# A change to a kernel

A Trainium2 kernel in Tile. Each change is traced through the code before it is run; then its result is given, and at the end why.

## The inputs

From the reference program:

~~~python
D_MODEL = 1024
BATCH = 1
SEQ = 2048
DEPTH = 1
A_HEADS = 8
A_HEAD_DIM = 64
A_WIDTH = A_HEADS * A_HEAD_DIM
DECAY_LORA = 64
ICLR_LORA = 64
DECAY_SCALE = 0.6065306597
GN_EPS = 64e-5
B_HEADS = 8
QK_NOPE_DIM = 64
QK_ROPE_DIM = 32
V_HEAD_DIM = 64
Q_LORA_RANK = 256
KV_LORA_RANK = 128
B_WIDTH = B_HEADS * V_HEAD_DIM
ROPE_THETA = 10000.0
Q_BLOCK = 128
NORM_EPS = 1e-6
N_BRANCHES = 2
SHIFT_COLS = 3 * A_WIDTH + DECAY_LORA + ICLR_LORA
IN_COLS = SHIFT_COLS + A_WIDTH + Q_LORA_RANK + KV_LORA_RANK + QK_ROPE_DIM + B_WIDTH + N_BRANCHES * D_MODEL
kernel_name = 'hybrid_rwkv7_mla_gated_block'
_drawn_inputs = setup_inputs
def setup_inputs(seed: int = 0) -> dict:
    key = jax.random.key(seed)
    ks = jax.random.split(key, 24)
    n = lambda i, shape, s=1.0: s * jax.random.normal(ks[i], shape, jnp.float32)
    x = n(0, (BATCH, SEQ, D_MODEL))
    positions = (jnp.arange(SEQ, dtype=jnp.int32)[None, :]
                 + jax.random.randint(ks[1], (BATCH, 1), 0, 1024, dtype=jnp.int32))
    return {
        'x': x,
        'positions': positions,
        'g_pre': 1.0 + n(2, (D_MODEL,), 0.05),
        'w_in': n(3, (D_MODEL, IN_COLS), D_MODEL ** -0.5),
        'b_gate': n(4, (N_BRANCHES * D_MODEL,), 0.01),
        'mu_shift': jax.random.uniform(ks[5], (SHIFT_COLS,), jnp.float32),
        'w0': n(6, (A_WIDTH,), 0.5),
        'w_decay_up': n(7, (DECAY_LORA, A_WIDTH), 0.1),
        'a0': n(8, (A_WIDTH,), 0.5),
        'w_iclr_up': n(9, (ICLR_LORA, A_WIDTH), 0.5 * ICLR_LORA ** -0.5),
        'k_k': 0.85 + n(10, (A_WIDTH,), 0.05),
        'k_a': 1.0 + n(11, (A_WIDTH,), 0.05),
        'r_k': n(12, (A_HEADS, A_HEAD_DIM), 0.1),
        'gn_gain': 1.0 + n(13, (A_WIDTH,), 0.05),
        'gn_bias': n(14, (A_WIDTH,), 0.01),
        'w_out_a': n(15, (A_WIDTH, D_MODEL), A_WIDTH ** -0.5),
        'g_q': 1.0 + n(16, (Q_LORA_RANK,), 0.05),
        'w_uq': n(17, (Q_LORA_RANK, B_HEADS * (QK_NOPE_DIM + QK_ROPE_DIM)), Q_LORA_RANK ** -0.5),
        'g_kv': 1.0 + n(18, (KV_LORA_RANK,), 0.05),
        'w_ukv': n(19, (KV_LORA_RANK, B_HEADS * (QK_NOPE_DIM + V_HEAD_DIM)), KV_LORA_RANK ** -0.5),
        'w_out_b': n(20, (B_WIDTH, D_MODEL), B_WIDTH ** -0.5),
        'w_o': n(21, (D_MODEL, D_MODEL), D_MODEL ** -0.5),
        'g_post': 1.0 + n(22, (D_MODEL,), 0.05),
    }
def setup_inputs(seed=0):
    import zlib
    import numpy as np
    out = dict(_drawn_inputs(seed))
    spreads = {}
    factors = {'b_gate': 8.0,
     'k_k': 48.352,
     'gn_bias': 64.0,
     'g_q': 8.0,
     'g_kv': 8.0,
     'w0': 3.061,
     'w_decay_up': 6.136,
     'w_iclr_up': 2.937,
     'k_a': 8.0,
     'r_k': 2.729,
     'gn_gain': 8.0}
    for name, (base, spread) in spreads.items():
        noise = np.random.default_rng([zlib.crc32(name.encode()), seed]).standard_normal(out[name].shape)
        drawn = base * np.exp(spread * noise) if base else spread * noise
        out[name] = __import__('jax').numpy.asarray(drawn.astype(out[name].dtype))
    for name, factor in factors.items():
        out[name] = (out[name] * factor).astype(out[name].dtype)
    return out
~~~

## The kernel

This version passes the check below. Parts that the changes do not touch are left out, as marked.

~~~python
import math
from contextlib import ExitStack
import concourse.bass as bass
import concourse.tile as tile
from concourse import mybir
from concourse.masks import make_identity
from concourse._compat import with_exitstack
F32 = mybir.dt.float32
F32R = mybir.dt.float32r
I32 = mybir.dt.int32
BF16 = mybir.dt.bfloat16
AF = mybir.ActivationFunctionType
ALU = mybir.AluOpType
AX = mybir.AxisListType
PSUM = bass.MemoryType.PSUM
DRAM = bass.MemoryType.DRAM
P = 128
D = 1024
KC = D // P
HD = 64
NP = 4
# ... lines 22 to 24 left out
C_FEAT, C_ZA, C_CQ, C_CKV, C_KPE, C_ZB, C_G = 0, 1664, 2176, 2432, 2560, 2592, 3104
# ... lines 26 to 33 left out
def f32(ap):
    return ap.bitcast(F32)
# ... lines 36 to 38 left out
def hybrid_layer(ctx, tc, x, positions, g_pre, w_in, b_gate, mu_shift, w0, w_decay_up, a0, w_iclr_up, k_k, k_a,
                 r_k, gn_gain, gn_bias, w_out_a, g_q, w_uq, g_kv, w_ukv, w_out_b, w_o, g_post, out):
    nc = tc.nc
    V, A, G, PE = nc.vector, nc.scalar, nc.gpsimd, nc.tensor
    T = x.shape[0]
    NS = T // 512
    NT = T // P
    cp = ctx.enter_context(tc.tile_pool(name="cp", bufs=1))
# ... lines 47 to 49 left out
    st = ExitStack()
    sb = st.enter_context(tc.tile_pool(name="p1", bufs=1, reuse_waits="tile"))
    pp = st.enter_context(tc.tile_pool(name="p1s", bufs=1, reuse_waits="tile", space=PSUM))
    pst = ExitStack()
    sa = pst.enter_context(tc.tile_pool(name="p1a", bufs=1, reuse_waits="tile"))
    ppa = pst.enter_context(tc.tile_pool(name="p1as", bufs=1, reuse_waits="tile", space=PSUM))
    est = ExitStack()
    se = est.enter_context(tc.tile_pool(name="p1e", bufs=1, reuse_waits="tile", side="right"))
    x0 = []
    for i, (pool, tag, bufs) in enumerate(((sa, "xt", 2), (sa, "xt", 2), (sb, "AR", 2), (se, "Qg", 1))):
# ... lines 60 to 73 left out
        G.affine_select(out=mask[r * HD:(r + 1) * HD, 0:HD], in_=mask[r * HD:(r + 1) * HD, 0:HD],
                        pattern=[[1, HD]], compare_op=ALU.is_gt, fill=0.0, base=0, channel_multiplier=-1)
        G.affine_select(out=mask[r * HD:(r + 1) * HD, HD:P], in_=mask[r * HD:(r + 1) * HD, HD:P],
                        pattern=[[1, HD]], compare_op=ALU.is_ge, fill=0.0, base=0, channel_multiplier=-1)
    osel = cp.tile([P, NS, HD], F32, name="osel")
# ... lines 79 to 114 left out
        G.affine_select(out=nbias, in_=nbias, pattern=[[0, 1]], compare_op=ALU.not_equal, fill=EPS, base=-r,
                        channel_multiplier=1)
# ... lines 117 to 119 left out
        G.affine_select(out=losgn[32 * r:32 * r + 32], in_=losgn[32 * r:32 * r + 32], pattern=[[0, 1]],
                        compare_op=ALU.is_ge, fill=0.0, base=-16, channel_multiplier=1)
# ... lines 122 to 150 left out
    def dtile(name, shape, dt=F32):
        return dr.tile(shape, dt, name=name)
# ... lines 153 to 155 left out
    d_kr = dtile("d_kr", [32, 2, T], F32R)
    d_ya = {(p, s): dtile(f"d_ya{p}_{s}", [P, 512]) for p in range(NP) for s in range(NS)}
    d_ob = {(p, s): dtile(f"d_ob{p}_{s}", [P, 512]) for p in range(NP) for s in range(NS)}
# ... lines 159 to 161 left out
    d_x = {(s, k): dtile(f"d_x{s}_{k}", [P, 4, 512]) for s in range(NS - 1) for k in range(4)}
    d_zg = {(s, i): dtile(f"d_zg{s}_{i}", [P, 512]) for s, n in ((NS - 1, 24), (NS - 2, 18)) for i in range(n)}
    d_lat = {(i, s): dtile(f"d_lat{i}_{s}", [P, 512]) for i in range(3) for s in range(NS)}
    def make_xT(pool, psp, ptag, pbufs, s, g_rep, Xs):
        XH, XL = Xs
        for i in range(4):
# ... lines 168 to 177 left out
            if s:
                G.tensor_scalar(ss, ss, 1.0 / D, EPS, op0=ALU.mult, op1=ALU.add)
                G.tensor_tensor(rstd, ss, mhalf[:, 0:1], op=ALU.pow)
            else:
                V.tensor_scalar(ss, ss, 1.0 / D, EPS, op0=ALU.mult, op1=ALU.add)
                A.activation(ss, ss, AF.Sqrt)
                V.reciprocal(rstd, ss)
            V.scalar_tensor_tensor(xt, xt, rstd, g_rep, op0=ALU.mult, op1=ALU.mult)
            for k in range(2):
                pt = psp.tile([P, 512], F32, name="xps", tag=ptag, bufs=pbufs)
                for c in range(4):
                    PE.transpose(pt[:, c * P:(c + 1) * P], xt[:, (4 * k + c) * P:(4 * k + c + 1) * P], ident)
                pv = pt.rearrange("p (c t) -> p c t", c=4)
                hi = XH[:, 4 * k:4 * k + 4, i * P:(i + 1) * P]
                A.copy(hi, pv)
                V.tensor_tensor(XL[:, 4 * k:4 * k + 4, i * P:(i + 1) * P], pv, f32(hi), op=ALU.subtract)
        if s < NS - 1:
            for k in range(4):
                nc.sync.dma_start(d_x[s, k], f32(Xs[k // 2][:, k % 2 * 4:k % 2 * 4 + 4, :]))
    def load_xT(Xs, s):
        for k in range(4):
            G.dma_start(Xs[k // 2][:, k % 2 * 4:k % 2 * 4 + 4, :], d_x[s, k])
# ... lines 200 to 224 stand in the diff
            t = slice(i * 512 // cut, (i + 1) * 512 // cut)
            mm3(ps[:, t], [(w[c], (XH[:, c, t], XL[:, c, t])) for c in range(KC)])
    with st:
        lora = []
        for nm, wsrc, base in (("wd", w_decay_up, 0), ("wa", w_iclr_up, 64)):
            raw = sa.tile([P, 512], F32, name="lraw", tag="fsh", bufs=2)
            for r in range(2):
                nc.sync.dma_start(raw[r * HD:(r + 1) * HD, :], wsrc)
            w1 = se.tile([P, 512], F32R, name=f"{nm}1", bufs=1)
            w2 = se.tile([P, 512], F32R, name=f"{nm}2", bufs=1)
            G.tensor_copy(w1, raw)
            G.memset(f32(w2), 0.0)
            G.tensor_tensor(w2[base:base + HD, :], raw[base:base + HD, :], f32(w1[base:base + HD, :]),
                            op=ALU.subtract)
            lora.append((w1, w2))
# ... lines 240 to 246 left out
        def shift(ps, j):
            mf = sa.tile([P, 512], F32, name="mf", tag="mf", bufs=2)
            A.mul(mf, ps, col("mu", j))
            f = sa.tile([P, 512], F32, name="fsh", tag="fsh", bufs=2)
            V.scalar_tensor_tensor(f[:, 1:512], ps[:, 1:512], dcol(OMU, j), mf[:, 0:511], op0=ALU.mult, op1=ALU.add)
# ... lines 252 to 259 stand in the diff
        def rope_tables():
            W = [P, NT, 16]
            posi = se.tile([P, NT], I32, name="posi", tag="Qg", bufs=1)
            nc.sync.dma_start(posi, positions.rearrange("(t p) -> p t", p=P), allow_slow_non_contiguous=True)
# ... lines 264 to 272 left out
            for k, step in enumerate((65536.0, 64.0)):
                pt = se.tile(W, F32, name=f"part{k}", tag="rf", bufs=2)
                m = MAGIC * step
                V.tensor_scalar(pt, rest, m, m, op0=ALU.add, op1=ALU.subtract)
                nr = se.tile(W, F32, name=f"rest{k}", tag="sqe", bufs=2)
                V.tensor_tensor(nr, rest, pt, op=ALU.subtract)
                V.tensor_scalar(pt, pt, 1.0 / step, None, op0=ALU.mult)
                parts.append((pt, step))
# ... lines 281 to 285 left out
            def reduce_turns(t):
                V.tensor_scalar(tmp2, t, MAGIC, MAGIC, op0=ALU.add, op1=ALU.subtract)
                V.tensor_tensor(t, t, tmp2, op=ALU.subtract)
            from fractions import Fraction
            inv2pi = Fraction(0.15915494309189533577) + Fraction(-9.839338337591243e-18)
            for pt, step in parts:
# ... lines 292 to 302 left out
            V.tensor_scalar(hpart, rest, MAGIC / 1024.0, MAGIC / 1024.0, op0=ALU.add, op1=ALU.subtract)
# ... lines 304 to 307 left out
            for h in (h1, h2, h3):
                V.tensor_scalar(tmp, hpart, h, None, op0=ALU.mult)
                reduce_turns(tmp)
                V.tensor_tensor(frac, frac, tmp, op=ALU.add)
            V.tensor_scalar(tmp, rest, float(inv2pi), None, op0=ALU.mult)
            V.tensor_tensor(frac, frac, tmp, op=ALU.add)
# ... lines 314 to 321 left out
            V.tensor_scalar(frac, frac, 0.25, None, op0=ALU.add)
# ... lines 323 to 331 left out
            for s in range(NS):
                pr = pp.tile([P, 512], F32, name="pr", tag="e", bufs=1)
                for i in range(4):
                    PE.transpose(pr[:, i * P:(i + 1) * P], cs[:, s * 4 + i, :], ident)
                rt = sb.tile([P, 512], F32, name="rt", tag="bs", bufs=1)
                A.copy(rt, pr)
                nc.sync.dma_start(d_rope[:, s * 512:(s + 1) * 512], rt)
        def proj_seg(s):
            make_xT(sa, ppa, "pj", 2, s, g_rep, X)
# ... lines 341 to 361 stand in the diff
                yield
# ... lines 363 to 376 stand in the diff
            rb = sa.tile([P, 512], F32, name="rb", tag="fsh", bufs=2)
            V.tensor_tensor(ra[0:32], ps[0:32, :], rt[0:32, :], op=ALU.mult)
            V.tensor_tensor(rb[0:32], ps[32:64, :], rt[32:64, :], op=ALU.mult)
            G.tensor_tensor(ra[0:32], ra[0:32], rb[0:32], op=ALU.add)
            kr = [sa.tile([P, 512], F32R, name=f"kr{k}", tag="mf", bufs=2) for k in range(2)]
            split(kr[0][0:32], kr[1][0:32], ra[0:32], G, G)
            for k in range(2):
                G.dma_start(d_kr[:, k, cols_], kr[k][0:32])
            yield
        def gates_seg():
            xs = NS - 1
            for s, i in d_zg:
                if s != xs:
                    xs = s
                    load_xT(X, s)
                ps = pj()
                c0 = (C_ZA, C_ZB, C_G, C_G + 4 * P, C_G + 8 * P, C_G + 12 * P)[i // 4] + (i % 4) * P
                proj(ps, wtile(c0), X)
                th = sa.tile([P, 512], F32, name="thg", tag="mf", bufs=2)
                if i < 8:
                    A.activation(th, ps, AF.Tanh, scale=0.5)
                    V.scalar_tensor_tensor(th, th, 1.0, ps, op0=ALU.add, op1=ALU.mult)
# ... lines 399 to 401 left out
                yield
        def uv_new():
            return sb.tile([P, 2, NP, HD], F32, name="uv", tag="uv", bufs=5)
        def elem(hs, E):
# ... lines 406 to 411 left out
            n2 = pp.tile([P, 512], F32, name="n2", tag="e", bufs=1)[:, 0:256]
            kfs = []
            for p in range(NP):
# ... lines 415 to 419 left out
                PE.matmul(n2[32 * p:32 * p + 32, :], lhsT=s_hd, rhs=sq, start=True, stop=(p >= 2),
                          skip_group_check=True)
            lats = []
            for i in range(3):
# ... lines 424 to 429 left out
                PE.matmul(n2[32 * w:32 * w + 32, :], lhsT=(s_cq, s_kv)[w], rhs=sq, start=False, stop=(i >= 1),
                          skip_group_check=True)
# ... lines 432 to 440 left out
            for i in range(3):
                f = lats[i]
                bc = pp.tile([P, 512], F32, name="bc", tag="e", bufs=1)
# ... lines 444 to 449 left out
            hl = [se.tile([P, 256], F32R, name=f"hl{k}", tag=f"hl{k}", bufs=1) for k in range(2)]
# ... lines 451 to 511 left out
        def zblock(hs, E, c):
            Z = zm(hs, c)
            for h in range(2):
# ... lines 515 to 519 left out
                for j in range(2):
                    r = slice(h * HD + 32 * j, h * HD + 32 * j + 32)
                    q0 = j * 32 + h * 16 + 4 * c
# ... lines 523 to 532 left out
        def tokmaj(hs, E):
# ... lines 534 to 545 left out
            for i in range(2):
# ... lines 547 to 549 left out
                for c2 in range(2):
                    for h in range(2):
                        dst = uvs[2 * i + c2][(1 - h) * HD:(2 - h) * HD, h, :, :]
                        src = pv[c2 * HD:(c2 + 1) * HD, :, h * HD:(h + 1) * HD]
# ... lines 554 to 558 left out
        def invert(hs, E):
# ... lines 560 to 569 left out
            X = E["X"] = Xinv[hs % 2]
# ... lines 571 to 581 left out
        def merge(hs, E):
            X = E["X"]
# ... lines 584 to 607 left out
        def chunk(hs, E, c, nu):
            Z, X, uv, pcs = zm(hs, c), E["X"], E["uv"][c], E["pcs"]
# ... lines 610 to 738 left out
        sv = vst.enter_context(tc.tile_pool(name="pv", bufs=1, reuse_waits="tile", side="right"))
        sk = kst.enter_context(tc.tile_pool(name="pk", bufs=1, reuse_waits="tile", side="right"))
        nmask2 = sv.tile([P, 2, P], F32R, name="nmask2")
        ident2 = sv.tile([P, 2, P], F32R, name="ident2")
        for k, (dst, op, fill) in enumerate(((nmask2, ALU.is_ge, -1e30), (ident2, ALU.not_equal, 1.0))):
# ... lines 744 to 750 left out
            A.copy(dst, half)
        identr = sv.tile([P, P], F32R, name="identr")
        A.copy(identr, ident)
        Vt = [sk.tile([P, NT, 3 * P], F32, name="Vt0"), sv.tile([P, NT, P], F32, name="Vt1", tag="vt1", bufs=1)]
        kvl = sk.tile([P, 2, T], F32R, name="kvl")
        for s in range(NS):
            G.dma_start(kvl[:, :, s * 512:(s + 1) * 512], d_kv[s])
        wv3 = w_ukv.rearrange("k (h n) -> k h n", n=P)
        kws, qws = {}, {}
        def attn_weights(p, pool, bufs):
            kraw = pool.tile([P, 2, HD], F32, name="kraw", tag="kraw", bufs=1)
            nc.sync.dma_start(kraw, wv3[:, 2 * p:2 * p + 2, 0:HD])
            kwh = pool.tile([P, P], F32R, name="kwh", tag="kwh", bufs=1)
            kwl = pool.tile([P, P], F32R, name="kwl", tag="kwl", bufs=1)
            split(kwh, kwl, kraw.rearrange("p h n -> p (h n)"), A, V)
            kws[p], qws[p] = (kwh, kwl), []
            hq = [w_uq[:, (2 * p + h) * 96:(2 * p + h + 1) * 96] for h in range(2)]
            for pieces in ([(HD * h, HD, hq[h][:, 0:HD]) for h in range(2)],
# ... lines 769 to 771 left out
                qws[p].append(load_w(pool, None, 2, P, bufs=bufs, tag="wq", pieces=pieces))
# ... lines 773 to 776 left out
        split(vh, vl, vraw, A, V)
        run(step(NH))
        for t in range(NT):
            ps = pp.tile([P, 512], F32, name="pv2", **(dict(tag="z", bufs=2) if t % 3 else dict(tag="e", bufs=1)))
            ts_ = slice(t * P, (t + 1) * P)
            mm3(ps, [((kvl[:, 0, ts_], kvl[:, 1, ts_]), (vh, vl))])
            A.copy(Vt[0][:, t, :], ps[:, 0:3 * P])
            V.tensor_copy(Vt[1][:, t, :], ps[:, 3 * P:512])
        run(gates_seg())
        pst.close()
        NQ = 3
        sw = kst.enter_context(tc.tile_pool(name="pw", bufs=1, reuse_waits="tile", side="right"))
# ... lines 789 to 811 stand in the diff
        def load_cq(g, pool):
            t = pool.tile([P, 2, 2, 512], F32R, name="cqt", tag="cqt", bufs=1)
            G.dma_start(t, d_cq[g])
            return t
        def load_rt(g, pool):
            t = pool.tile([P, 512], F32, name="rt", tag="rt", bufs=2)
            nc.sync.dma_start(t, d_rope[:, g * 512:(g + 1) * 512])
            return t
# ... lines 820 to 856 stand in the diff
                for c in range(g + 1):
                    w = 512 if c < g else (j + 1) * P
                    ks_ = slice(c * 512, c * 512 + w)
# ... lines 860 to 871 stand in the diff
            m1 = sb.tile([P, 2, 4], F32, name="m1", tag="m1", bufs=2)
            V.tensor_reduce(m1, mx[:, :, :, 0:g + 1], axis=AX.X, op=ALU.max)
            mh = sb.tile([P, 2, 4], F32R, name="mh", tag="mh", bufs=2)
            V.tensor_scalar(mh, m1, -1.0, None, op0=ALU.mult)
# ... lines 876 to 882 stand in the diff
        key_tiles(kp, 0)
        qst = ExitStack()
        sq = qst.enter_context(tc.tile_pool(name="pq", bufs=1, reuse_waits="tile", side="right"))
        Q0 = q_tiles(sq, "x")
        with tc.tile_pool(name="pks", bufs=1, reuse_waits="tile", space=PSUM) as ppk:
            for _ in queries(0, Q0, sq, ppk, "pk", 1, load_cq(0, sq), load_rt(0, sq)):
                pass
    first.close()
    scale = 1.0 / math.sqrt(96.0)
# ... lines 892 to 897 stand in the diff
        G.memset(bself, 0.0)
        for g in range(NS):
            for h in range(2):
                sl = bself[h * HD:(h + 1) * HD, g, h * HD:(h + 1) * HD]
                for k in (0, 32):
                    G.affine_select(out=sl, in_=sl, pattern=[[0, HD]], compare_op=ALU.not_equal, fill=1.0, base=-g - k,
                                    channel_multiplier=1)
        G.tensor_copy(bsel, bself)
# ... lines 906 to 925 stand in the diff
                diag = kb >= 4 * g
                for k, (kt, qt, n) in enumerate(((kh, QH, HD), (kh, QL, HD), (kl, QH, HD), (KR4, QR, HD),
# ... lines 928 to 998 stand in the diff
        gp_rep = sb.tile([P, D], F32, name="gp_rep")
        nc.sync.dma_start(gp_rep, g_post.rearrange("(o n) -> o n", o=1).to_broadcast([P, D]))
        def pj():
            return pp.tile([P, 512], F32, name="pj3", tag="pj", bufs=2)
        def t_(name, bufs=2):
            return sb.tile([P, 512], F32, name=name, tag=name, bufs=bufs)
# ... lines 1005 to 1010 stand in the diff
            B = []
            for br, c0, dsrc in ((0, C_ZA, d_ya), (1, C_ZB, d_ob)):
                BH = sb.tile([P, NP, 512], F32R, name=f"BH{br}", tag=f"BH{br}", bufs=1)
                BL = sb.tile([P, NP, 512], F32R, name=f"BL{br}", tag=f"BL{br}", bufs=1)
                for p in range(NP):
                    y = t_("yin")
                    nc.sync.dma_start(y, dsrc[p, s])
                    th = t_("th3")
                    if (s, 4 * br + p) in d_zg:
# ... lines 1020 to 1026 stand in the diff
                    split(BH[:, p, :], BL[:, p, :], y, A, e3)
                B.append((BH, BL))
            MH = sb.tile([P, KC, 512], F32R, name="MH", tag="MH", bufs=1)
            ML = sb.tile([P, KC, 512], F32R, name="ML", tag="ML", bufs=1)
            for m in range(KC):
                prods = []
                for br, wsrc in ((0, w_out_a), (1, w_out_b)):
                    tg = t_("tg")
                    if (s, 8 + br * KC + m) in d_zg:
                        nc.sync.dma_start(tg, d_zg[s, 8 + br * KC + m])
# ... lines 1037 to 1046 stand in the diff
                    prods.append(tg)
                G.tensor_tensor(prods[0], prods[0], prods[1], op=ALU.add)
                split(MH[:, m, :], ML[:, m, :], prods[0], A, G)
            nx = [t for t in order[si + 1:] if (t, 23) not in d_zg][:1]
            if nx and nx[0] != xs:
                xs = nx[0]
                load_xT(X, xs)
            h2 = [sb.tile([P, D], F32, name=f"h2{i}", tag=f"h2{i}", bufs=1) for i in range(4)]
            ss = sb.tile([P, 4, 2], F32, name="ss3", tag="ss3", bufs=2)
            s4 = sb.tile([P, 4], F32, name="s4", tag="s4", bufs=2)
            for n in range(2):
# ... lines 1058 to 1069 stand in the diff
                    mm3(po, [((MH[:, c, is_], ML[:, c, is_]), ws[c]) for c in range(KC)])
                    sq = pp.tile([P, 512], F32, name="sq3", tag="tr", bufs=2)
                    A.activation(sq, po, AF.Square, accum_out=ss[:, i, n:n + 1])
                    V.tensor_copy(h2[i][:, ns_], po)
# ... lines 1074 to 1076 left out
                    G.tensor_tensor(si_, ss[:, i, 0:1], ss[:, i, 1:2], op=ALU.add)
                    G.tensor_scalar(si_, si_, 1.0 / D, 4.0 * EPS, op0=ALU.mult, op1=ALU.add)
                    G.tensor_tensor(si_, si_, mhalf[:, 0:1], op=ALU.pow)
                    tt = s * 4 + i
                    for k in range(2):
                        ks_ = slice(k * 512, (k + 1) * 512)
                        hk = h2[i][:, ks_]
                        xr = ring[:, (2 * i + k) % 4, :]
                        nc.sync.dma_start(xr, x[tt * P:(tt + 1) * P, ks_])
                        V.scalar_tensor_tensor(hk, hk, si_, gp_rep[:, ks_], op0=ALU.mult, op1=ALU.mult)
                        (V if k else G).tensor_tensor(hk, hk, xr, op=ALU.add)
                        nc.sync.dma_start(out[tt * P:(tt + 1) * P, ks_], hk)
    vst.close()
_INS = ['x', 'positions', 'g_pre', 'w_in', 'b_gate', 'mu_shift', 'w0', 'w_decay_up', 'a0', 'w_iclr_up', 'k_k', 'k_a',
        'r_k', 'gn_gain', 'gn_bias', 'w_out_a', 'g_q', 'w_uq', 'g_kv', 'w_ukv', 'w_out_b', 'w_o', 'g_post']
_FLAT = {'x': (2048, 1024), 'positions': (2048,), 'r_k': (512,)}
def kernel(**inputs):
    import numpy as _np
    import concourse.bacc as _bacc
    from concourse.bass_utils import run_bass_kernel_spmd as _run
    nc = _bacc.Bacc("TRN2", target_bir_lowering=False, num_devices=1)
    arrays, args = {}, []
    for name in _INS:
# ... lines 1100 to 1103 left out
        args.append(nc.dram_tensor(f"in_{name}_dram", a.shape, mybir.dt.from_np(a.dtype), kind="ExternalInput").ap())
    args.append(nc.dram_tensor("out_0_dram", (2048, 1024), F32, kind="ExternalOutput").ap())
    with tile.TileContext(nc, schedule_with_timeline_sim=True) as tc:
        hybrid_layer(tc, *args)
    r = _run(nc, [arrays], core_ids=[0])
    return r.results[0]["out_0_dram"].reshape(1, 2048, 1024)
~~~

## The check

Each version is built for the chip and then run in the instruction-level simulator with its race detector on. The run must end, and the outputs must be finite and agree with the reference within bounds. A version can fail by a data race, a semaphore race, a deadlock, NaN or inf, wrong values, a read of memory that it has not written, or a refusal by the build. The simulator fills memory that was never written with NaN and refuses most reads of bytes that still belong to an earlier tile. Tile gives a tile its slot at its first write; tiles of one tag take their slots in the order in which the code first writes them, while other ready work may be reordered; a deadlock over slots is found when the kernel is built.

## Change 1, to the kernel above

~~~diff
--- before.py
+++ after.py
@@ -200,25 +200,34 @@
     def split(hi, lo, src, ehi, elo):
         (ehi.copy if ehi is A else ehi.tensor_copy)(hi, src)
         elo.tensor_tensor(lo, src, f32(hi), op=ALU.subtract)
-    def load_w(pool, src, nk, n, elo=None, bufs=3, tag="w", pieces=None, raws=2):
+    d_w = {}
+    def load_w(pool, src, nk, n, elo=None, bufs=3, tag="w", pieces=None, raws=2, key=None, keep=True):
         res = []
+        kept = d_w.get(key)
+        if key is not None and kept is None and keep:
+            d_w[key] = dtile(f"d_w{key}", [P, -(-nk // 4), 2, 4, n])
         for k0 in range(0, nk, 4):
             m = min(4, nk - k0)
-            raw = pool.tile([P, m, P], F32, name=f"{tag}raw", tag=f"{tag}raw", bufs=raws)
-            for lo_, n_, ap in (pieces or [(0, n, src)]):
-                nc.sync.dma_start(raw[:, :, lo_:lo_ + n_],
-                                  ap[k0 * P:(k0 + m) * P, :].rearrange("(c p) n -> p c n", p=P))
-            wh = pool.tile([P, m, P], F32R, name=f"{tag}h", tag=f"{tag}h", bufs=bufs)
-            wl = pool.tile([P, m, P], F32R, name=f"{tag}l", tag=f"{tag}l", bufs=bufs)
-            split(wh[:, :, 0:n], wl[:, :, 0:n], raw[:, :, 0:n], A, elo or G)
-            res += [(wh[:, c, 0:n], wl[:, c, 0:n]) for c in range(m)]
+            w = pool.tile([P, 2, m, P], F32R, name=f"{tag}hl", tag=f"{tag}hl", bufs=bufs)
+            wn = w if n == P else w[:, :, :, 0:n]
+            if kept is not None:
+                nc.sync.dma_start(f32(wn), kept[:, k0 // 4])
+            else:
+                raw = pool.tile([P, m, P], F32, name=f"{tag}raw", tag=f"{tag}raw", bufs=raws)
+                for lo_, n_, ap in (pieces or [(0, n, src)]):
+                    nc.sync.dma_start(raw[:, :, lo_:lo_ + n_],
+                                      ap[k0 * P:(k0 + m) * P, :].rearrange("(c p) n -> p c n", p=P))
+                split(wn[:, 0], wn[:, 1], raw[:, :, 0:n], A, elo or G)
+                if key is not None and keep:
+                    nc.sync.dma_start(d_w[key][:, k0 // 4], f32(wn))
+            res += [(w[:, 0, c, 0:n], w[:, 1, c, 0:n]) for c in range(m)]
         return res
-    def mm3(ps, pairs, stop=True):
+    def mm3(ps, pairs, stop=True, mm=PE.matmul):
         n = len(pairs)
         for i, ((lh, ll), (rh, rl)) in enumerate(pairs):
-            PE.matmul(ps, lhsT=lh, rhs=rh, start=(i == 0), stop=False)
-            PE.matmul(ps, lhsT=lh, rhs=rl, start=False, stop=False)
-            PE.matmul(ps, lhsT=ll, rhs=rh, start=False, stop=(stop and i == n - 1))
+            mm(ps, lhsT=lh, rhs=rh, start=(i == 0), stop=False)
+            mm(ps, lhsT=lh, rhs=rl, start=False, stop=False)
+            mm(ps, lhsT=ll, rhs=rh, start=False, stop=(stop and i == n - 1))
     def proj(ps, w, X, cut=1):
         XH, XL = X
         for i in range(cut):
@@ -252,8 +261,8 @@
             V.scalar_tensor_tensor(f[:, 0:1], ps[:, 0:1], dcol(OMU, j), halo[:, j:j + 1], op0=ALU.mult, op1=ALU.add)
             G.tensor_copy(halo[:, j:j + 1], mf[:, 511:512])
             return f
-        def wtile(c0, n=P, elo=None):
-            return load_w(sa, w_in[:, c0:c0 + n], KC, n, elo)
+        def wtile(c0, n=P, elo=None, keep=True):
+            return load_w(sa, w_in[:, c0:c0 + n], KC, n, elo, key=f"i{c0}", keep=keep)
         def pj():
             return ppa.tile([P, 512], F32, name="pj", tag="pj", bufs=2)
         X = [sa.tile([P, KC, 512], F32R, name=n) for n in ("xh", "xl")]
@@ -341,21 +350,23 @@
             if s == 0:
                 parameters()
             cols_ = slice(s * 512, (s + 1) * 512)
+            def later(i):
+                return bool(s or i % 2)
             ps = pj()
-            proj(ps, wtile(1536, elo=G if s else V), X, 2)
+            proj(ps, wtile(1536, elo=G if s else V, keep=later(0)), X, 2)
             f = shift(ps, 12)
             A.activation(f[0:HD, :], f[0:HD, :], AF.Tanh)
             nc.sync.dma_start(d_wa[s], f)
             yield
             for p in range(NP):
                 ps = pj()
-                proj(ps, wtile(512 + p * P), X)
+                proj(ps, wtile(512 + p * P, keep=later(p)), X)
                 f = shift(ps, 4 + p)
                 nc.sync.dma_start(d_f["k", p, s], f)
                 yield
             for i, c0 in enumerate((C_CQ, C_CQ + P, C_CKV)):
                 ps = pj()
-                proj(ps, wtile(c0), X)
+                proj(ps, wtile(c0, keep=later(i)), X)
                 f = sa.tile([P, 512], F32, name="lat", tag="fsh", bufs=2)
                 A.copy(f, ps)
                 nc.sync.dma_start(d_lat[i, s], f)
@@ -363,14 +374,14 @@
             for p in range(NP):
                 for nm, c0, j in (("r", 0, 0), ("v", 1024, 8)):
                     ps = pj()
-                    proj(ps, wtile(c0 + p * P), X)
+                    proj(ps, wtile(c0 + p * P, keep=later(j // 8)), X)
                     f = shift(ps, j + p)
                     nc.sync.dma_start(d_f[nm, p, s], f)
                     yield
             ps = pj()
             k1 = w_in[:, C_KPE:C_KPE + 32]
             proj(ps[0:HD, :], load_w(sa, None, KC, HD, pieces=[(0, 32, k1), (32, 16, k1[:, 16:32]),
-                                                               (48, 16, k1[:, 0:16])]), X)
+                                                               (48, 16, k1[:, 0:16])], key="kpe"), X)
             rt = sa.tile([P, 512], F32, name="rtab", tag="mf", bufs=2)
             nc.sync.dma_start(rt[0:HD], d_rope[32:96, cols_])
             ra = sa.tile([P, 512], F32, name="ra", tag="fsh", bufs=2)
@@ -789,23 +800,16 @@
         attn_weights(0, sw, 2)
         kp = kst.enter_context(tc.tile_pool(name="pkk", bufs=1, reuse_waits="tile", side="right"))
         KH, KL = [], []
-        KR4 = kp.tile([P, T], F32R, name="KR4")
-        KR5 = kp.tile([P, T], F32R, name="KR5")
-        for r in range(4):
-            G.dma_start(KR4[32 * r:32 * r + 32, :], d_kr[:, 0, :])
-        for h in range(2):
-            G.dma_start(KR5[HD * h:HD * h + 32, :], d_kr[:, 1, :])
-            V.memset(f32(KR5[HD * h + 32:HD * h + 33, :]), 1.0)
         def key_tiles(pool, i):
             KH.append(pool.tile([P, T], F32R, name=f"KH{i}"))
             KL.append(pool.tile([P, T], F32R, name=f"KL{i}"))
-        def keys(p, psp, ptag, pbufs):
+        def keys(p, psp, ptag, pbufs, mm):
             kwh, kwl = kws[p]
             for s in range(0, NS, 2):
                 ps = psp.tile([P, 2, 512], F32, name="pk", tag=ptag, bufs=pbufs)
                 for k in range(2):
                     ss_ = slice((s + k) * 512, (s + k + 1) * 512)
-                    mm3(ps[:, k, :], [((kwh, kwl), (kvl[:, 0, ss_], kvl[:, 1, ss_]))])
+                    mm3(ps[:, k, :], [((kwh, kwl), (kvl[:, 0, ss_], kvl[:, 1, ss_]))], mm=mm)
                 ss_ = slice(s * 512, (s + 2) * 512)
                 split(KH[p % 2][:, ss_], KL[p % 2][:, ss_], ps.rearrange("p k t -> p (k t)"), A, V)
                 yield
@@ -820,37 +824,38 @@
         def q_tiles(pool, i):
             return [pool.tile([P, 512], F32R, name=f"Q{k}{i}") for k in "HLRM"]
         HR = [slice(h * HD, (h + 1) * HD) for h in range(2)]
-        def queries(i, Q, sb, psp, ptag, pbufs, cqt=None, rt=None):
+        def queries(i, Q, sb, psp, ptag, pbufs, cqt=None, rt=None, mm=PE.matmul):
             p, g = divmod(i, NS)
             if g == 0:
                 if p:
                     attn_weights(p, sb, 2)
-                yield from keys(p, psp, ptag, pbufs)
+                yield from keys(p, psp, ptag, pbufs, mm)
             if cqt is None:
                 cqt = load_cq(g, sb)
                 rt = load_rt(g, sb)
             QH, QL, QR, QM = Q
-            kh = KH[p % 2]
             pq = psp.tile([P, 2, 512], F32, name="pq", tag=ptag, bufs=pbufs)
             for k in range(2):
                 ps = pq[:, k, :]
-                mm3(ps, [(qws[p][k][c], (cqt[:, c, 0, :], cqt[:, c, 1, :])) for c in range(2)])
+                mm3(ps, [(qws[p][k][c], (cqt[:, c, 0, :], cqt[:, c, 1, :])) for c in range(2)], mm=mm)
                 if k == 0:
                     split(QH, QL, ps, A, V)
-                    yield
             ra = sb.tile([HD, 512], F32, name="qra", tag="qra", bufs=1)
-            rb = sb.tile([HD, 512], F32, name="qrb", tag="qrb", bufs=1)
             V.tensor_tensor(ra, ps[0:HD, :], rt[0:HD, :], op=ALU.mult)
-            V.tensor_tensor(rb, ps[HD:P, :], rt[HD:P, :], op=ALU.mult)
-            G.tensor_tensor(ra, ra, rb, op=ALU.add)
+            V.tensor_tensor(ps[HD:P, :], ps[HD:P, :], rt[HD:P, :], op=ALU.mult)
+            V.tensor_tensor(ra, ra, ps[HD:P, :], op=ALU.add)
             hl = sb.tile([HD, 2, 512], F32R, name="qhl", tag="qhl", bufs=1)
-            split(hl[:, 0], hl[:, 1], ra, A, G)
+            split(hl[:, 0], hl[:, 1], ra, A, V)
             for h in range(2):
                 r = slice(32 * h, 32 * h + 32)
                 nc.sync.dma_start(f32(QR[HD * h:HD * h + 32, :]), f32(hl[r, 0]))
                 nc.sync.dma_start(f32(QR[HD * h + 32:HD * h + HD, :]), f32(hl[r, 1]))
                 nc.sync.dma_start(f32(QM[HD * h:HD * h + 32, :]), f32(hl[r, 0]))
             yield
+        def row_max(i, Q, KR4, sb, psp, ptag, pbufs, mm=PE.matmul):
+            p, g = divmod(i, NS)
+            QH, QL, QR, QM = Q
+            kh = KH[p % 2]
             mx = sb.tile([P, 2, 4, NS], F32, name="mx", tag="mx", bufs=2)
             for j in range(4):
                 js = slice(j * P, (j + 1) * P)
@@ -860,12 +865,12 @@
                     pm = psp.tile([P, 2, 512], F32, name="pm", tag=ptag, bufs=pbufs)
                     for k, (qt, kt) in enumerate(((QH, kh), (QR, KR4))):
                         for h in range(2):
-                            PE.matmul(pm[:, h, 0:w], lhsT=qt[HR[h], js], rhs=kt[HR[h], ks_], start=(k == 0),
+                            mm(pm[:, h, 0:w], lhsT=qt[HR[h], js], rhs=kt[HR[h], ks_], start=(k == 0),
                                       stop=(k == 1 and c < g))
                     if c == g:
                         for a in range(2):
                             for h in range(2):
-                                PE.matmul(pm[:, h, w - P:w], lhsT=nmask2[HR[h], a, :], rhs=ident2[HR[h], a, :],
+                                mm(pm[:, h, w - P:w], lhsT=nmask2[HR[h], a, :], rhs=ident2[HR[h], a, :],
                                           start=False, stop=(a == 1))
                     V.tensor_reduce(mx[:, :, j, c], pm[:, :, 0:w], axis=AX.X, op=ALU.max)
                     yield
@@ -876,7 +881,7 @@
             pn = psp.tile([P, 2, 512], F32, name="pn", tag=ptag, bufs=pbufs)
             for h in range(2):
                 for j in range(4):
-                    PE.matmul(pn[0:1, h, j * P:(j + 1) * P], lhsT=mh[:, h, j:j + 1], rhs=identr, start=True, stop=True)
+                    mm(pn[0:1, h, j * P:(j + 1) * P], lhsT=mh[:, h, j:j + 1], rhs=identr, start=True, stop=True)
             for h in range(2):
                 A.copy(QM[HD * h + 32:HD * h + 33, :], pn[0:1, h, :])
             yield
@@ -892,6 +897,13 @@
     with ExitStack() as st:
         sb = st.enter_context(tc.tile_pool(name="p2", bufs=1, reuse_waits="tile"))
         pp = st.enter_context(tc.tile_pool(name="p2s", bufs=1, reuse_waits="tile", space=PSUM))
+        KR4 = sb.tile([P, T], F32R, name="KR4")
+        KR5 = sb.tile([P, T], F32R, name="KR5")
+        for r in range(4):
+            G.dma_start(KR4[32 * r:32 * r + 32, :], d_kr[:, 0, :])
+        for h in range(2):
+            G.dma_start(KR5[HD * h:HD * h + 32, :], d_kr[:, 1, :])
+            V.memset(f32(KR5[HD * h + 32:HD * h + 33, :]), 1.0)
         Q = [q_tiles(sb, i) for i in range(NQ)]
         bsel = sb.tile([P, NS, P], F32R, name="bsel")
         bself = sb.tile([P, NS, P], F32, name="bself", tag="pt", bufs=4)
@@ -906,20 +918,22 @@
         rsgn = sb.tile([P, 1], F32, name="rsgn")
         for k in range(4):
             G.memset(rsgn[32 * k:32 * k + 32], -1.0 * (k % 2))
-        pair = {}
-        def attend(i):
+        pair, late, after = {}, [], []
+        def mm(*args, **kw):
+            tc.keep_in_program_order(PE.matmul(*args, **kw))
+        def flush(n):
+            while len(late) > n:
+                late.pop(0)()
+        def follow():
+            if after:
+                after.pop(0)()
+        def attend(i, slot):
             p, g = divmod(i, NS)
             QH, QL, QR, QM = Q[i % NQ] if i else Q0
             kh, kl = KH[p % 2], KL[p % 2]
-            if g == 0:
-                pair["sum"] = pp.tile([P, 512], F32, name="psum_s", tag="sum", bufs=1)
-                pair["O"] = sb.tile([P, NS, 512], F32, name="Ou", tag="Ou", bufs=1)
-            psum_s, Ou = pair["sum"], pair["O"]
-            po = pp.tile([P, 512], F32, name="po", tag="po", bufs=1)
-            acc = None
             nk = 4 * g + 4
-            late = []
-            for kb in range(nk):
+            cur = {}
+            def scores(kb):
                 q0 = max(0, kb - 4 * g) * P
                 ks_ = slice(kb * P, (kb + 1) * P)
                 pst = pp.tile([P, 2, 512], F32, name="pst", tag="st", bufs=2)
@@ -928,71 +942,116 @@
                                                  (KR5, QM, 33))):
                     for h in range(2):
                         r = slice(h * HD, h * HD + n)
-                        PE.matmul(pst[:, h, q0:512], lhsT=kt[r, ks_], rhs=qt[r, q0:512], start=(k == 0),
-                                  stop=(k == 4 and not diag))
+                        mm(pst[:, h, q0:512], lhsT=kt[r, ks_], rhs=qt[r, q0:512], start=(k == 0),
+                           stop=(k == 4 and not diag))
                 if diag:
                     for a in range(2):
                         for h in range(2):
-                            PE.matmul(pst[:, h, q0:q0 + P], lhsT=ident2[HR[h], a, :], rhs=nmask2[HR[h], a, :],
-                                      start=False, stop=(a == 1))
+                            mm(pst[:, h, q0:q0 + P], lhsT=ident2[HR[h], a, :], rhs=nmask2[HR[h], a, :],
+                               start=False, stop=(a == 1))
                 if kb == 0:
-                    pt = sb.tile([P, 2, 512], F32, name="acc", tag="acc", bufs=2)
-                    acc = pt
+                    pt = cur["acc"] = sb.tile([P, 2, 512], F32, name="acc", tag="acc", bufs=2)
                 else:
                     pt = sb.tile([P, 2, 512], F32, name="pt", tag="pt", bufs=4)
                 A.activation(pt[:, :, q0:512], pst[:, :, q0:512], AF.Exp, scale=scale)
-                def values_in(kb=kb, q0=q0, pt=pt):
+                def values_in():
+                    if kb == 0:
+                        cur["po"] = pp.tile([P, 512], F32, name="po", tag="po", bufs=1)
+                    po = cur["po"]
                     for h in range(2):
-                        PE.matmul(po[h * HD:(h + 1) * HD, q0:512],
-                                  lhsT=Vt[p // 3][:, kb, (2 * p % 6 + h) * HD:(2 * p % 6 + h + 1) * HD],
-                                  rhs=pt[:, h, q0:512], start=(kb == 0), stop=(kb == nk - 1))
+                        mm(po[h * HD:(h + 1) * HD, q0:512],
+                           lhsT=Vt[p // 3][:, kb, (2 * p % 6 + h) * HD:(2 * p % 6 + h + 1) * HD],
+                           rhs=pt[:, h, q0:512], start=(kb == 0), stop=(kb == nk - 1))
                     if kb:
-                        e = V if kb % 2 else G
-                        e.tensor_tensor(acc[:, :, q0:512], acc[:, :, q0:512], pt[:, :, q0:512], op=ALU.add)
+                        acc = cur["acc"]
+                        G.tensor_tensor(acc[:, :, q0:512], acc[:, :, q0:512], pt[:, :, q0:512], op=ALU.add)
+                    if kb == nk - 1:
+                        ou = sb.tile([P, 512], F32, name="Ou", tag=f"Ou{g}", bufs=1 if g else 2)
+                        A.copy(ou, po)
+                        pair[p, g] = ou
+                        after.append(total)
                 late.append(values_in)
-                if len(late) > 2:
-                    late.pop(0)()
-                    late.pop(0)()
-                yield
-            while late:
-                late.pop(0)()
-            for h in range(2):
-                PE.matmul(psum_s[h * HD:(h + 1) * HD, :], lhsT=osel[:, g, :], rhs=acc[:, h], start=(g == 0),
-                          stop=(g == NS - 1), skip_group_check=True)
-            A.copy(Ou[:, g, :], po)
-            yield
-            if g == NS - 1:
-                rec = sb.tile([P, 2, 512], F32, name="rec", tag="pt", bufs=4)[:, 0]
-                V.reciprocal(rec, psum_s)
-                rhl = sb.tile([P, 2, 512], F32R, name="rhl", tag="pt", bufs=4)
-                A.copy(rhl[:, 0], rec)
-                V.scalar_tensor_tensor(rhl[:, 1], f32(rhl[:, 0]), rsgn, rec, op0=ALU.mult, op1=ALU.add)
-                for g_ in range(0, NS, 2):
-                    bc = pp.tile([P, 2, 512], F32, name="bc2", tag="mx", bufs=1)
-                    for k in range(2):
-                        PE.matmul(bc[:, k, :], lhsT=bsel[:, g_ + k, :], rhs=rhl[:, 1], start=True, stop=True)
-                    V.tensor_tensor(Ou[:, g_:g_ + 2, :], Ou[:, g_:g_ + 2, :], bc, op=ALU.mult)
-                    for k in range(2):
-                        nc.sync.dma_start(d_ob[p, g_ + k], Ou[:, g_ + k, :])
-                    yield
+            def total():
+                if g == 0:
+                    pair["sum"] = pp.tile([P, 512], F32, name="psum_s", tag="sum", bufs=1)
+                ps = pair["sum"]
+                for h in range(2):
+                    mm(ps[h * HD:(h + 1) * HD, :], lhsT=osel[:, g, :], rhs=cur["acc"][:, h], start=(g == 0),
+                       stop=(g == NS - 1), skip_group_check=True)
+                if g == NS - 1:
+                    rec = kp2.tile([P, 512], F32, name="rec", tag="rec", bufs=1)
+                    for k in range(4):
+                        V.reciprocal(rec[:, k * P:(k + 1) * P], ps[:, k * P:(k + 1) * P])
+                    rech = kp2.tile([P, 512], F32R, name="rech", tag="rech", bufs=1)
+                    A.copy(rech, rec)
+                    rhl = kp2.tile([P, 512], F32R, name="rhl", tag="rhl", bufs=1)
+                    V.scalar_tensor_tensor(rhl, f32(rech), rsgn, rec, op0=ALU.mult, op1=ALU.add)
+                    after.extend([lambda: None, lambda: norm(0, rhl), lambda: norm(2, rhl)])
+            def norm(g_, rhl):
+                bc = pp.tile([P, 2, 512], F32, name="bc2", tag="mx", bufs=1)
+                for k in range(2):
+                    mm(bc[:, k, :], lhsT=bsel[:, g_ + k, :], rhs=rhl, start=True, stop=True)
+                for k in range(2):
+                    ou = pair.pop((p, g_ + k))
+                    V.tensor_tensor(ou, ou, bc[:, k, :], op=ALU.mult)
+                    nc.sync.dma_start(d_ob[p, g_ + k], ou)
+            for kb in range(0, nk, 2):
+                slot(0)
+                scores(kb)
+                slot(1)
+                scores(kb + 1)
+                slot(0)
+                todo = bool(after)
+                flush(2)
+                if todo:
+                    follow()
         NG = NP * NS
-        nq = 1
+        steps, due = [], [0]
+        for i in range(1, NG):
+            g = i % NS
+            prep = [(queries(i, Q[i % NQ], sb, pp, "mx", 1, mm=mm), max(0, i - NQ + 1))] * (1 if g else 3)
+            at_ = len(steps) - 3 if i > 1 else 0
+            steps[at_:at_] = prep
+            steps += [(row_max(i, Q[i % NQ], KR4, sb, pp, "mx", 1, mm=mm), 0)] * (4 * g + 5)
+            due.append(len(steps))
+        done, kbs, gone = 0, 0, 0
+        def step_():
+            nonlocal done
+            gen, need = steps[done]
+            if need > gone:
+                return False
+            next(gen, None)
+            done += 1
+            return True
+        def slot(spare):
+            nonlocal kbs
+            if not spare:
+                kbs += 1
+            if done + spare < min(len(steps), 24 + (len(steps) - 24) * kbs // (10 * NG)):
+                step_()
+        for _ in row_max(0, Q0, KR4, sb, pp, "mx", 1, mm=mm):
+            pass
         for i in range(NG):
-            if i == NG - NS:
+            while done < due[i] and step_():
+                pass
+            assert done >= due[i], (i, done, due)
+            attend(i, slot)
+            gone = i + 1
+            if i == 0:
+                qst.close()
+                kp2 = st.enter_context(tc.tile_pool(name="p2k", bufs=1, reuse_waits="tile"))
+                key_tiles(kp2, 1)
+            if i == NG - NS - 1:
+                while done < due[NG - NS]:
+                    step_()
+                flush(0)
                 kst.close()
                 sx = vst.enter_context(tc.tile_pool(name="px", bufs=1, reuse_waits="tile", side="right"))
                 X = [sx.tile([P, KC, 512], F32R, name=n) for n in ("xh3", "xl3")]
                 load_xT(X, 0)
-            while nq < min(i + NQ, NG):
-                for _ in queries(nq, Q[nq % NQ], sb, pp, "mx", 1):
-                    pass
-                nq += 1
-            for _ in attend(i):
-                pass
-            if i == 0:
-                qst.close()
-                kp = st.enter_context(tc.tile_pool(name="p2k", bufs=1, reuse_waits="tile"))
-                key_tiles(kp, 1)
+        flush(0)
+        while after:
+            follow()
     with ExitStack() as st:
         sb = st.enter_context(tc.tile_pool(name="p3", bufs=1, reuse_waits="tile"))
         pp = st.enter_context(tc.tile_pool(name="p3s", bufs=1, reuse_waits="tile", space=PSUM))
@@ -1005,6 +1064,7 @@
         ring = sv.tile([P, 4, 512], F32, name="ring", tag="vt1", bufs=1)
         order = [0, 3, 1, 2]
         xs = 0
+        d_wf = {}
         for si, s in enumerate(order):
             stored = (s, 23) in d_zg
             e3 = V if stored else G
@@ -1020,7 +1080,8 @@
                         nc.sync.dma_start(th, d_zg[s, 4 * br + p])
                     else:
                         ps = pj()
-                        proj(ps, load_w(sx, w_in[:, c0 + p * P:c0 + (p + 1) * P], KC, P, elo=V, raws=4, bufs=4), X)
+                        proj(ps, load_w(sx, w_in[:, c0 + p * P:c0 + (p + 1) * P], KC, P, elo=V, bufs=5,
+                                        key=f"i{c0 + p * P}"), X)
                         A.activation(th, ps, AF.Tanh, scale=0.5)
                         V.scalar_tensor_tensor(th, th, 1.0, ps, op0=ALU.add, op1=ALU.mult)
                     V.scalar_tensor_tensor(y, th, 0.5, y, op0=ALU.mult, op1=ALU.mult)
@@ -1037,10 +1098,10 @@
                     else:
                         ps = pj()
                         c0 = C_G + br * D + m * P
-                        proj(ps, load_w(sx, w_in[:, c0:c0 + P], KC, P, elo=V, raws=4, bufs=4), X)
+                        proj(ps, load_w(sx, w_in[:, c0:c0 + P], KC, P, elo=V, bufs=5, key=f"i{c0}"), X)
                         A.activation(tg, ps, AF.Tanh, scale=0.5, bias=dcol(HBG, br * KC + m))
                     po = pp.tile([P, 512], F32, name="py", tag="py", bufs=4)
-                    wo = load_w(sx, wsrc[:, m * P:(m + 1) * P], NP, P, elo=e3, raws=4, bufs=4)
+                    wo = load_w(sx, wsrc[:, m * P:(m + 1) * P], NP, P, elo=e3, bufs=5, key=f"o{br}_{m}")
                     BH, BL = B[br]
                     mm3(po, [(wo[c], (BH[:, c, :], BL[:, c, :])) for c in range(NP)])
                     V.scalar_tensor_tensor(tg, tg, 1.0, po, op0=ALU.add, op1=ALU.mult)
@@ -1058,12 +1119,16 @@
                 ns_ = slice(n * 512, (n + 1) * 512)
                 ws = []
                 for c in range(KC):
-                    raw = sb.tile([P, 512], F32, name="wfr", tag="wfr", bufs=2)
-                    nc.sync.dma_start(raw, w_o[c * P:(c + 1) * P, ns_])
-                    wh = sb.tile([P, 512], F32R, name="wfh", tag="wfh", bufs=8)
-                    wl = sb.tile([P, 512], F32R, name="wfl", tag="wfl", bufs=8)
-                    split(wh, wl, raw, A, V)
-                    ws.append((wh, wl))
+                    wf = sb.tile([P, 2, 512], F32R, name="wf", tag="wf", bufs=8)
+                    if (n, c) in d_wf:
+                        nc.sync.dma_start(f32(wf), d_wf[n, c])
+                    else:
+                        d_wf[n, c] = dtile(f"d_wf{n}_{c}", [P, 2, 512])
+                        raw = sb.tile([P, 512], F32, name="wfr", tag="wfr", bufs=2)
+                        nc.sync.dma_start(raw, w_o[c * P:(c + 1) * P, ns_])
+                        split(wf[:, 0], wf[:, 1], raw, A, V)
+                        nc.sync.dma_start(d_wf[n, c], f32(wf))
+                    ws.append((wf[:, 0], wf[:, 1]))
                 for i in range(4):
                     po = pp.tile([P, 512], F32, name="pout", tag="py", bufs=4)
                     is_ = slice(i * P, (i + 1) * P)
~~~

### Trace

1. The diff, in order.
- `load_w`: one tile `[P, 2, m, P]` under tag `{tag}hl` replaces `h`/`l`; split weights go to DRAM tiles `d_w[key]` and come back. `mm3` takes `mm`.
- `wtile`, `proj_seg`: `key`, `keep=later(i)`.
- KR4/KR5 move from `pkk` to `p2`; `keys` takes `mm`.
- `queries`: no `rb`; an in-place product in PSUM; `row_max` becomes a separate generator.
- `attend`: plain function with `scores`, `late`, `after`, `total`, `norm`; tags `acc`, `pt`, `Ou{g}`, `po`, `sum`, `mx`, `rec`, `rech`, `rhl`.
- Scheduler: `steps`, `due`, `step_`, `slot`, and a new place for `kst.close()`.
- Phase 3: keyed weights with bufs 5 and raws 2; `wf` and `d_wf`.

2. Weight cache. `kept = d_w.get(key)` is read before `d_w[key]` is assigned, so the first keeping call takes the raw path and stores `wn` to `[:, k0 // 4]` for k0 = 0 and 4. Is any cached tile read before its store? With s=0 and even i, `keep` is False and no entry is made; s=1 makes it and s=2 reads it. For nk=8 both halves are stored in the same call. `kpe` has n=64, and `[P,2,4,64]` matches on both sides. The `i{c0}` keys used in phase 3 were all made by `gates_seg`, since s=NS-1 covers all 24 indices. The `o{br}_{m}` keys are made at s=0 in phase 3. These orders are writer before reader under the same name, and Tile tracks them.

3. Space of the cache. In `sa`: 3×4096 B against 3×2048+3×2048, equal. In `sx`: 5×4096+2×2048 = 24 KiB against 8×2048+4×2048 = 24 KiB, equal. `wf`: 8×4096 B = 32 KiB, as before. No growth.

4. `queries` operands. `V.tensor_tensor(ps[HD:P, :], ps[HD:P, :], rt[HD:P, :])` has one PSUM input and an fp32 PSUM output. The following add has `ra` in SBUF and `ps` in PSUM, again one PSUM input. The Trainium skill's PSUM page allows VectorE at most one tensor input from PSUM, and 4-byte writes. Both are legal.

5. PSUM banks in phase 2: `st` 2×2, `mx` 2, `po` 1, `sum` 1, which is 8. It fits exactly.

6. Slots in `attend`. `late` holds at most four entries before `flush(2)`, and the `pt` tag has 4 slots. Can `acc` (2 bufs) block at group 6? total(3) is issued in the second trip of attend(4), the placeholder and two norms in the first three trips of attend(5), and total(4) in its fourth. `acc` for group 6 is first written after that. No cycle here.

7. `kst.close()` after attend(11): `flush(0)` first issues the values of p=2 from `Vt[0]`. KR4/KR5 now live in `p2`, which stays open. `keys(3)` reads `kvl` inside the steps already driven to `due[12]`. Closed for those reads.

8. Scheduler lists by hand. `queries` yields 3 times for g=0, otherwise once. `row_max` yields 4(g+1) times for tiles, then once more after `m1`, `mh`, `pn` and the `A.copy(QM[HD * h + 32:HD * h + 33, :], ...)`: 4g+5 in all, matching the list. So the last `next` is the one that writes row 32 of each half of QM.
- i=1: 1+9, `due[1]` = 10.
- i=2: prep inserted at 7, length 24, `due[2]` = 24.
- i=3: prep inserted at 21, then 17 steps, length 42, `due[3]` = 42.
- i=4: `at_` = 39, three `queries(4)` steps go to indices 39, 40, 41.

`due[3]` was recorded before that last insertion. The last three steps of `row_max(3)` are thereby moved from 39–41 to 42–44. Does `done >= due[3]` still mean that `row_max(3)` has finished? By the list alone it does not: it needs 45.

9. Does the running lead make up the difference? Each trip of `attend` calls slot(0), slot(1), slot(0), so at most 3 steps.
- attend(0): 2 trips, `done` 0→6, limit at least 25.
- attend(1): topped up to 10. Indices 0–9 leave one step of `row_max(1)`, index 10. The first `slot(0)` precedes `scores(0)` and runs index 10, so QM of group 1 is written in time. Then 4 trips in all: 10→22. `queries(3)` at 21 needs gone ≥ 1, which holds.
- attend(2): topped up to 24. Index 24, the last of `row_max(2)`, runs at the first `slot(0)`. Six trips: 24→42. The limit at kbs=13 is 24+13=37 and at kbs=24 is 24+25=49, so it never stops a step. `queries(4)` needs gone ≥ 2, which holds.
- attend(3): `done` = 42 = `due[3]`, so the while loop does nothing and the assert passes.

10. attend(3), first trip. kbs=25, limit 50: `slot(0)` runs index 42, the 15th `next` of `row_max(3)` (j=3, c=2). Then `scores(0)` issues its matmuls, including `(KR5, QM, 33)` with `r = slice(h * HD, h * HD + n)`: rows 0–32 and 64–96 of QM. Then `slot(1)` runs index 43, `scores(1)` reads the same rows, and only the closing `slot(0)` runs index 44, which writes rows 32 and 96.

11. Who wrote those rows earlier? Group 3 uses `Q[3 % 3]` = `Q[0]`. Group 0 used the separate `Q0`, so `Q[0]` has its first use here. `queries(3)` writes only `QM[HD * h:HD * h + 32, :]` by DMA. `q_tiles` only allocates. No printed memset covers row 32. Can Tile reorder the later copy ahead of the matmul? Tile derives dependencies from program order, so the copy becomes a write after that read, and `mm` keeps the matmuls in program order besides. The first matmuls with K=33 therefore read rows 32 and 96 of QM, which nobody has written in this tile; they hold the fill, or bytes of a phase-1 tile from the same space.

12. Remaining places. Groups 7 and 11 have the same three-step displacement (95 against `due[7]`=92, 145 against 142) and depend on the lead by then; they come after group 3 anyway. The total of the left side of SBUF with KR4/KR5 in `p2` cannot be formed, since tiles of `cp` are left out; `pkk` gives back the same 16 KiB on the right.

13. Weighing. The weight cache, the operands, PSUM and the slots close. The read of QM rows 32 and 96 in attend(3) follows from fixed Python counts and is present on every schedule; no semaphore can help, because the write is later in the program. A refusal for space is only possible. If the read were let through, NaN or wrong scores would follow, but the read comes first. The forecast is a read of unwritten memory at the first score block of group 3.

Verdict before the run: it reads memory that it has not written, or goes out of bounds (chance of passing: 6 in 100).

### Result

The version read memory that it had not written, or went out of bounds.

~~~text
RuntimeError: Attempt to read data for sbuf tensor QM0_11863 (id: 1496) accessed memory that's potentially conflicting with
  - Xinv1_433 (line 251, id: 35)
~~~

## Trying a fix

Steps 8 to 11 of the trace found this fault: `QM0` is the QM of `Q[0]`, first used by group 3, and `Xinv1` is the phase-1 tile whose bytes rows 32 and 96 still hold. The repair must count `prep` in the preceding `due`, so that `due[3]` is 45; groups 7 and 11 and the one-step insertions need it too.

~~~diff
--- before.py
+++ after.py
@@ -1012,4 +1012,6 @@
             prep = [(queries(i, Q[i % NQ], sb, pp, "mx", 1, mm=mm), max(0, i - NQ + 1))] * (1 if g else 3)
             at_ = len(steps) - 3 if i > 1 else 0
+            if i > 1:
+                due[-1] += len(prep)
             steps[at_:at_] = prep
             steps += [(row_max(i, Q[i % NQ], KR4, sb, pp, "mx", 1, mm=mm), 0)] * (4 * g + 5)
~~~

With `due[1]`, `due[2]` and `due[3]` at 11, 25 and 45, every `row_max` ends before its `attend`. The pulled-in `queries(i + 1)` needs gone of at least i - 1 while gone is i, so no assert or endless loop follows. No tile is added, so the space totals stay. The issue order changes slightly, which could expose a slot cycle, and phase 3 has not yet been seen to run; both risks look modest. Chance of passing: 82 in 100.

The patched version passed the check.

The pass confirms the cure: no row of QM is read before its copy, and phase 3 and the slots hold on this order. The patched version was not run on a chip. Where the lead falls short, the last one or three steps of `row_max(i)` now come before attend(i) instead of in its slots; the inserted `queries(i + 1)` lay below the old threshold already. The code shows no further place to mend.

## Why change 1 failed

The rule comes from the message and the description of the check: the simulator refuses most reads of bytes that conflict with an earlier tile, and the matmul's read of QM is one of them. A recorded threshold must therefore count the steps inserted below it. Before the change, `for _ in queries(nq, Q[nq % NQ], sb, pp, "mx", 1):` ran each generator to its end, the QM copy included, before its `attend`.

By the code a chip would be harmed too (not run): KR5 row 32 is 1.0, so foreign bytes would be added to the scores of key blocks 0 and 1, while later blocks get the true shift.

The trace in hindsight. Steps 8 to 11 decided it and hold. Recounted, 192 steps in all give the limits 37, 49 and 50 that the trace uses, and the lead does bring `done` to exactly 42. The result settles step 11's doubt: the bytes belonged to a phase 1 tile. The space total that step 12 could not form rests on left-out lines of `cp`; the run got as far as this read, so the build did not refuse.

At groups 7 and 11 the lead of step 12 would not have helped: the limits at their first `slot(0)`, 92 and 134, do not exceed the recorded 92 and 142, so no step would run there. Groups 10, 13 and 14, with 124, 160 and 174 recorded, 125, 161 and 175 needed and limits of 121, 155 and 163, have the same gap from a one-step insertion. In all five groups QM rows 32 and 96 would be old values of an earlier group, which are written bytes. The failing run did not reach these groups, and the patched version mends them by the same line.

To carry over. When a change interleaves steps of several generators in one list and records thresholds by list length, recompute each threshold after every later insertion below it, and check that the step writing an operand's last row lies below it.
